# A change to a kernel

A Trainium2 kernel in raw Bass. Each change is traced through the code before it is run; then its result is given, and at the end why.

## The inputs

From the reference program:

~~~python
D_MODEL = 1024
BATCH = 1
SEQ = 1024
DEPTH = 1
DEC_BATCH = 8
DEC_SEQ = 4
PAST_LEN = 256
PAGE_SIZE = 128
HEAD_DIM = 64
N_HEADS = D_MODEL // HEAD_DIM
H_A = N_HEADS // 2
H_B = N_HEADS - H_A
KVH_B = 2
GROUP_B = H_B // KVH_B
IDX_HEADS = 8
IDX_DIM = 64
PATTERNS = ((128, 1), (512, 4), (2048, 16))
MAX_WINDOW = 2048
BAND = 128
TOPK_MAX = 256
QBLOCK = 128
ROPE_THETA = 500000.0
ROPE_DIM = HEAD_DIM // 4
D_FF = -(-8 * D_MODEL // (3 * 256)) * 256
EPS = 1e-6
PROJ_SIZES = (H_A * HEAD_DIM, H_A * HEAD_DIM, H_A * HEAD_DIM,
              H_B * HEAD_DIM, KVH_B * HEAD_DIM, KVH_B * HEAD_DIM,
              IDX_HEADS * IDX_DIM, IDX_DIM, IDX_HEADS)
PROJ_WIDTH = sum(PROJ_SIZES)
kernel_name = "hybrid_dilated_dsa_decoder_step"
_drawn_inputs = setup_inputs
def setup_inputs(seed: int = 0) -> dict:
    key = jax.random.key(seed)
    ks = jax.random.split(key, 24)
    f32 = jnp.float32
    n_pages = PAST_LEN // PAGE_SIZE
    n_pool = (5 * DEC_BATCH * n_pages + 3) // 4
    win_buf = min(MAX_WINDOW, PAST_LEN)
    nrm = lambda k, shape, scale=1.0: jax.random.normal(k, shape, f32) * scale
    gain = lambda k, shape: 1.0 + 0.02 * jax.random.normal(k, shape, f32)
    perm = jax.random.permutation(ks[8], n_pool)
    page_table = perm[:DEC_BATCH * n_pages].reshape(DEC_BATCH, n_pages).astype(jnp.int32)
    return {
        "x_prompt": nrm(ks[0], (BATCH, SEQ, D_MODEL)),
        "x_sample": nrm(ks[1], (DEC_BATCH, DEC_SEQ, D_MODEL)),
        "state_win_k": nrm(ks[2], (DEPTH, DEC_BATCH, win_buf, H_A, HEAD_DIM)),
        "state_win_v": nrm(ks[3], (DEPTH, DEC_BATCH, win_buf, H_A, HEAD_DIM)),
        "cache_k": nrm(ks[4], (DEPTH, n_pool, PAGE_SIZE, KVH_B, HEAD_DIM)),
        "cache_v": nrm(ks[5], (DEPTH, n_pool, PAGE_SIZE, KVH_B, HEAD_DIM)),
        "cache_idx_k": nrm(ks[6], (DEPTH, n_pool, PAGE_SIZE, IDX_DIM)),
        "page_table": page_table,
        "c_prompt": nrm(ks[7], (BATCH, D_MODEL)),
        "c_sample": nrm(ks[9], (DEC_BATCH, D_MODEL)),
        "w_ada": nrm(ks[10], (DEPTH, D_MODEL, 6 * D_MODEL), 0.5 * D_MODEL ** -0.5),
        "b_ada": nrm(ks[11], (DEPTH, 6 * D_MODEL), 0.02),
        "norm1_g": gain(ks[12], (DEPTH, D_MODEL)),
        "w_in": nrm(ks[13], (DEPTH, D_MODEL, PROJ_WIDTH), D_MODEL ** -0.5),
        "q_norm_a": gain(ks[14], (DEPTH, HEAD_DIM)),
        "k_norm_a": gain(ks[15], (DEPTH, HEAD_DIM)),
        "q_norm_b": gain(ks[16], (DEPTH, HEAD_DIM)),
        "k_norm_b": gain(ks[17], (DEPTH, HEAD_DIM)),
        "w_out": nrm(ks[18], (DEPTH, D_MODEL, D_MODEL), D_MODEL ** -0.5),
        "norm2_g": gain(ks[19], (DEPTH, D_MODEL)),
        "w_gate_up": nrm(ks[20], (DEPTH, D_MODEL, 2 * D_FF), D_MODEL ** -0.5),
        "w_down": nrm(ks[21], (DEPTH, D_FF, D_MODEL), D_FF ** -0.5),
    }
def setup_inputs(seed=0):
    import zlib
    import numpy as np
    out = dict(_drawn_inputs(seed))
    spreads = {}
    factors = {'norm1_g': 2.882,
     'q_norm_a': 8.0,
     'k_norm_a': 3.037,
     'q_norm_b': 8.0,
     'k_norm_b': 2.856,
     'norm2_g': 8.0}
    for name, (base, spread) in spreads.items():
        noise = np.random.default_rng([zlib.crc32(name.encode()), seed]).standard_normal(out[name].shape)
        drawn = base * np.exp(spread * noise) if base else spread * noise
        out[name] = __import__('jax').numpy.asarray(drawn.astype(out[name].dtype))
    for name, factor in factors.items():
        out[name] = (out[name] * factor).astype(out[name].dtype)
    return out
~~~

## The kernel

This version passes the check below. Parts that the changes do not touch are left out, as marked.

~~~python
from contextlib import ExitStack
import numpy as np
import concourse.bass as bass
from concourse import mybir
F32 = mybir.dt.float32
F32R = mybir.dt.float32r
BF16 = mybir.dt.bfloat16
U32 = mybir.dt.uint32
U8 = mybir.dt.uint8
I32 = mybir.dt.int32
ALU = mybir.AluOpType
ACT = mybir.ActivationFunctionType
AX = mybir.AxisListType
P = 128
D = 1024
KD = D // P
SEQ = 1024
NSEQ = 8
TSEQ = 4
NSAMP = NSEQ * TSEQ
TOK = SEQ + NSAMP
THIRD = TOK // 3
NTILE = SEQ // P
HD = 64
PAST = 256
NEWW = PAST + NSAMP
DFF = 2816
NF = DFF // P
EPS = 1e-6
NEG = -1e30
# ... lines 31 to 33 left out
IDXT = list(range(2, NTILE))
ROPE_H = 8
QA, KA, VA, QB, KB, VB, IQ, IK, IW, PROJ = 0, 512, 1024, 1536, 2048, 2176, 2304, 2816, 2880, 2888
PERS_END = 20480
# ... lines 38 to 103 left out
def build(nc, A):
    T = Tensors(nc)
    ctx = ExitStack()
    with ctx:
        def sem(name):
            return ctx.enter_context(nc.semaphore(name))
        bank = [ctx.enter_context(nc.psum_tensor(f"bank{b}", [P, 512], F32)) for b in range(4)]
        wide = [ctx.enter_context(nc.psum_tensor(f"wide{b}", [P, 1024], F32)) for b in range(2)]
        ident = T.at("ident", [P, P], F32, 0)
# ... lines 113 to 117 left out
        mask_b = T.at("mask_b", [P, 36 * P], BF16, T.end)
        pers = T.end
        assert pers <= PERS_END, pers
        moff = [P * (i * (i + 1) // 2) for i in range(NTILE)]
        S = dict(T=T, sem=sem, bank=bank, wide=wide, ident=ident, causal=causal, ones=ones, modT=modT,
# ... lines 123 to 129 left out
    sem = S["sem"]
# ... lines 131 to 142 left out
    S.update(qn=qn, kn=kn, qst=qst, kst=kst, lst=lst, mask_a=mask_a, qS=qS, kH=kH, kL=kL)
    S.update(mask_in=sem("mask_in"), q_in=[sem(f"q_in{r}") for r in range(2)],
             kv_in=[sem(f"kv_in{r}") for r in range(2)], q_hi=sem("q_hi"), q_lo=sem("q_lo"), k_hi=sem("k_hi"),
             k_lo=sem("k_lo"), filled=sem("filled"), act_out=sem("act_out"), dve_out=sem("dve_out"))
def front(nc, A, S):
    T, sem, bank, wide = S["T"], S["sem"], S["bank"], S["wide"]
    ident, causal, ones, modT, vecT = S["ident"], S["causal"], S["ones"], S["modT"], S["vecT"]
    mask_sb, mask_b, moff = S["mask_sb"], S["mask_b"], S["moff"]
    ROWS = 6
# ... lines 152 to 196 left out
    LB = T.end
# ... lines 198 to 211 left out
    width = [(i + 1) * P for i in IDXT] + [NEWW]
    ioff = [sum(width[:a]) for a in range(7)]
    sco = T.at("sco", [P, sum(width)], F32, T.end)
# ... lines 215 to 232 left out
    sig = T.at("sig", [P, sum(width)], F32, LB)
# ... lines 234 to 240 left out
    BITS = 31
# ... lines 242 to 259 left out
    for c in LATE:
        order.append(c)
# ... lines 262 to 268 left out
    units = [(c, t) for c in range(len(proj)) for t in range(NTILE + 1)]
# ... lines 270 to 280 left out
    FIRST_SPLIT_AT = 4
    FIRST_TURN_AT = 6
    EARLY_SPLIT = 2
# ... lines 284 to 289 stand in the diff
        return kind(u) in ("qa", "ka", "qb", "kv")
    def roped(u):
        return normed(u) or kind(u) in ("iq", "ik")
    def heads(u):
        return {"kv": 2, "ik": 1}.get(kind(u), 4)
    norm_before = [sum(normed(v) for v in range(u)) for u in range(len(units) + 1)]
    rope_before = [sum(roped(v) for v in range(u)) for u in range(len(units) + 1)]
    GAIN = {"qa": 0, "ka": 1, "qb": 2, "kv": 3}
    def stores(u):
        c, t = units[u]
        kd, col, _ = proj[c]
        rows = NSAMP if t == NTILE else P
        tok = slice(t * P, t * P + rows)
        r = []
        if kd in ("qa", "qb"):
            base = col - QA if kd == "qa" else 512 + col - QB
            r = [(A["scr_q"][tok, base:base + 256], 0, 256)]
        elif kd in ("ka", "va"):
# ... lines 308 to 311 left out
            else:
                full = A["win_k_s" if kd == "ka" else "win_v_s"]
                for n in range(NSEQ):
                    d = full[0, n, PAST:PAST + TSEQ, h0:h0 + 4, :].rearrange("t h d -> t (h d)")
# ... lines 316 to 354 left out
    pads = sem("pads_then_rows_then_selections")
# ... lines 356 to 363 left out
    cand_ready = sem("cand_ready")
# ... lines 365 to 404 left out
    with nc.Block() as block:
        @block.sync
        def _(sp):
# ... lines 408 to 415 left out
            sp.dma_start(ident[:], A["ident"]).then_inc(x_in[0], 16)
# ... lines 417 to 722 left out
        def _(act):
            def turned(t):
                rows = P if t < NTILE else NSAMP
                act.wait_ge(x_tr, 2 * t + 1)
                act.activation(xT[:, 0:4, t * P:t * P + rows],
                               x_bank[t % 2][0][:, 0:512].rearrange("p (k n) -> p k n", k=4)[:, :, 0:rows],
                               ACT.Copy).then_inc(x_lowT, 1)
# ... lines 730 to 733 left out
            def ada_evac(a):
# ... lines 735 to 737 left out
                act.activation(modn[:, a % 2, :], ada_bank[a][0][:, 0:WCH], ACT.Copy).then_inc(ada_nat, 1)
            def ada_bias(a):
                act.wait_ge(ada_tr, a + 1)
                for j in range(2):
                    m = 2 * PART[a] + j
                    last = act.activation(modT[:, m, :], ada_bank[a][1][:, 9 * j:9 * j + 9], ACT.Identity,
                                          bias=vecT[:, m:m + 1])
                last.then_inc(ada_done, 1)
            def split_w(n):
# ... lines 747 to 755 left out
                act.activation(whi[:, c % 2, :, 0:w], raw[:, n % 3, :, 0:w], ACT.Copy).then_inc(whi_done, 1)
            def root(u):
                if u >= 0 and normed(u):
                    act.wait_ge(unit_read, u + 1)
                    act.activation(sd[:, u % ROWS, 0:heads(u)], ss[:, u % ROWS, 0:heads(u)], ACT.Sqrt,
                                   scale=1.0 / HD, bias=EPS).then_inc(sd_ready, 1)
            def unit(u):
# ... lines 763 to 766 left out
                if kd == "iq":
                    act.activation(iqn[:, t, col - IQ:col - IQ + 256], src[:, 0:256], ACT.Copy).then_inc(unit_read, 1)
                elif kd == "ik":
# ... lines 770 to 772 left out
                    act.activation(iw[0:rows, t, :], src[0:rows, P - 8:P], ACT.Copy,
                                   scale=float(8 ** -0.5 * HD ** -0.5)).then_inc(unit_read, 1)
                else:
                    if u - NIDX >= ROWS:
                        act.wait_ge(unit_st[u % ROWS], 16 * nst[u - ROWS])
                    last = act.activation(ubuf[:, u % ROWS, :], src[:, 0:256], ACT.Copy)
                    if normed(u):
                        for h in range(heads(u)):
                            cols = slice(h * HD, (h + 1) * HD)
                            last = act.activation(usq[:, u % 4, cols], src[:, cols], ACT.Square,
                                                  accum_out=ss[:, u % ROWS, h:h + 1])
                    last.then_inc(unit_read, 1)
            for step in START:
# ... lines 786 to 790 left out
                elif step == "rs":
                    act.wait_ge(x_ss, NTILE + 1)
                    for rows, c0, c1 in ((P, 0, NTILE), (NSAMP, NTILE, NTILE + 1)):
                        act.activation(xss[0:rows, 1, c0:c1], xss[0:rows, 0, c0:c1], ACT.Sqrt, scale=1.0 / D,
                                       bias=EPS).then_inc(x_ss, 1)
# ... lines 796 to 804 left out
            for th in range(3):
                cols = slice(th * THIRD, min((th + 1) * THIRD, SEQ))
                if th == 2:
                    act.wait_ge(scaled_x, 4)
                    act.activation(xhi[:, :, SEQ:TOK], xnorm[:, :, SEQ:TOK], ACT.Copy).then_inc(xhi_done, 1)
                for k in range(KD):
                    act.wait_ge(xn_ready, th * KD + k + 1)
                    act.activation(xhi[:, k, cols], xnorm[:, k, cols], ACT.Identity,
                                   bias=modT[:, k, 0:1]).then_inc(xhi_done, 1)
            split_w(base + 1)
            def iq_high(h):
                if h >= 2:
                    act.wait_ge(tr_fill, 4 + 2 * (h - 1))
                act.activation((qst[:, h % 2] if h else q0st)[:, :, 0, :], iqn[:, 2:NTILE, h * HD:(h + 1) * HD],
                               ACT.Copy).then_inc(iq_hi, 1)
            def copy_out(x):
                act.wait_ge(tr_fill, x + 1)
                if x < 4:
                    dst = (ikH, ikL)[x // 2][:, (x % 2) * 512:(x % 2) * 512 + 512]
                    act.activation(dst, bank[2 + x % 2][:], ACT.Copy).then_inc(tr_out, 1)
                else:
# ... lines 826 to 828 left out
                    act.activation(iqT[:, h % 2, 512:768], bank[2 + x % 2][:, 0:256], ACT.Copy).then_inc(tr_out, 1)
            for th in range(3):
                act.wait_ge(ikf_mm, th + 1)
                act.activation(ikF[:, th * THIRD:(th + 1) * THIRD],
                               wide[th // 2][:, 512 * (th % 2):512 * (th % 2) + THIRD], ACT.Copy).then_inc(ikf_out, 1)
# ... lines 834 to 837 left out
            for u in range(9, 18):
                unit(u)
                if u == 9 + 4:
                    act.wait_ge(unit_rope, rope_before[9])
                    act.activation(kk[:], ikn[:, 0:NTILE, :].unsqueeze(2).to_broadcast([P, NTILE, 2, HD]),
                                   ACT.Copy).then_inc(ik_split, 1)
# ... lines 844 to 893 left out
            def tally_wide(q):
                act.wait_ge(cand_ready, q + 1)
                for a in (4, 5):
                    last = act.activation(tally[:, ioff[a] - ioff[4]:ioff[a] - ioff[4] + width[a]], sig[:, ioff[a]:ioff[a] + width[a]], ACT.Sign,
                                          bias=cand[:, a:a + 1].bitcast(F32), accum_out=cnt[:, a:a + 1])
                last.then_inc(wide_tally, 1)
            def sample_relu():
# ... lines 901 to 909 stand in the diff
            ns = [n for n in range(ada_at + 3, len(order))]
            turns = []
            for n in ns:
                if n in ada_no:
# ... lines 914 to 916 left out
                    turns.append(ada_no[n])
                else:
# ... lines 919 to 921 left out
                    for t in range(NTILE + 1):
# ... lines 923 to 931 left out
                        if u >= len(units) - (NTILE + 1) + FIRST_TURN_AT:
                            y = t - FIRST_TURN_AT
                            for half, out in enumerate((S["act_out"], S["dve_out"])):
                                act.wait_ge(S["filled"], 2 * y + half + 1)
                                act.activation((S["qS"], S["kH"], S["kL"])[y][0][:, 512 * half:512 * half + 512],
                                               bank[2 + half][:], ACT.Copy).then_inc(out, 1)
                        if u == len(units) - (NTILE + 1) + FIRST_SPLIT_AT:
                            act.wait_ge(S["q_in"][0], 16)
                            act.activation(S["qst"][:, :, 0, :], S["qn"][0][:, :, 0:HD], ACT.Copy).then_inc(S["q_hi"], 1)
                            act.wait_ge(S["kv_in"][0], 16)
                            act.activation(S["kst"][:], S["kn"][0][:, :, 0:HD].unsqueeze(2)
                                           .to_broadcast([P, NTILE, 2, HD]), ACT.Copy).then_inc(S["k_hi"], 1)
                        if t == SAMPLE_AT + 1 and c < len(proj) - 1:
                            act.wait_ge(sx_mm, 2 + c - 2)
                            act.activation(samp[:, (c + 1) % 2, :], bank[3][:, WCH:2 * WCH],
                                           ACT.Copy).then_inc(sx_relu, 1)
                        if u >= len(units) - EARLY_MASKS:
                            put_mask(u - len(units) + EARLY_MASKS)
# ... lines 950 to 953 left out
                        if t == 1 and n + 1 == len(order):
                            load_first_head()
# ... lines 956 to 963 stand in the diff
            pool.memset(xhi[:, :, TOK:1152].bitcast(F32), 0.0)
            pool.memset(cT[:], 0.0)
            pool.memset(xlo[:, :, TOK:1152].bitcast(F32), 0.0).then_inc(pads, 1)
# ... lines 967 to 973 left out
            def split_half(n, half):
                c = proj_no[n]
                k = slice(4 * half, 4 * half + 4)
# ... lines 977 to 979 left out
                if half == 1:
# ... lines 981 to 985 left out
            def rotate(u):
                c, t = units[u]
# ... lines 988 to 1015 left out
                pool.tensor_tensor(x[:, :, 0:16], a_, b_, ALU.add).then_inc(unit_rope, 1)
# ... lines 1017 to 1049 left out
            ns = [n for n in range(ada_at + 3, len(order)) if n not in ada_no]
            for h in range(8):
                if h:
# ... lines 1053 to 1061 stand in the diff
            pool.wait_ge(sx_tr, 3)
            pool.tensor_tensor(xsamp[:], xhi[:, :, SEQ:TOK].bitcast(F32), xlo[:, :, SEQ:TOK].bitcast(F32),
                               ALU.add).then_inc(pads, 1)
            for q, n in enumerate(ns):
                c = proj_no[n]
                for t in range(NTILE + 1):
                    u = c * (NTILE + 1) + t
                    if roped(u):
                        rotate(u)
# ... lines 1071 to 1078 stand in the diff
                        pool.wait_ge(S["k_hi"], 1)
# ... lines 1080 to 1087 stand in the diff
            def link(ins):
                chain[0] += 1
                ins.then_inc(dve, 1)
            def joined():
                v.wait_ge(dve, chain[0])
            def turned(t):
# ... lines 1094 to 1098 left out
            def ada_bias(a):
# ... lines 1100 to 1102 left out
                v.tensor_tensor(modT[:, m:m + 2, :], ada_bank[a][1][:, 0:18].rearrange("p (j n) -> p j n", j=2),
                                vecT[:, m:m + 2].unsqueeze(2).to_broadcast([P, 2, 9]),
                                ALU.add).then_inc(ada_done, 1)
# ... lines 1106 to 1127 left out
            for step in START:
                if step[0] == "x":
                    turned(int(step[1:]))
                elif step == "small":
                    v.wait_ge(small_t, 9)
                    v.wait_ge(pads, 1)
                    v.tensor_copy(cT[:, :, 0:9], bank[0][:, 0:72].rearrange("p (k n) -> p k n", n=9))
                    v.tensor_copy(vecT[:], bank[1][:, 0:64]).then_inc(small_e, 1)
                elif step == "rs":
# ... lines 1137 to 1139 left out
                    v.wait_ge(pads, 1)
# ... lines 1141 to 1145 left out
                elif step[:3] == "ada" and int(step[3:]):
# ... lines 1147 to 1149 left out
                    if a == ada_at // 2:
                        v.wait_ge(ada_done, ada_at // 2)
                        v.scalar_tensor_tensor(out=sc1[:], in0=modT[:, 8:16, :], scalar=1.0,
                                               in1=vecT[:, 48:56].unsqueeze(2).to_broadcast([P, KD, 9]),
                                               op0=ALU.add, op1=ALU.mult).then_inc(scaled_x, 1)
# ... lines 1155 to 1164 left out
            v.tensor_tensor(xs, xs, modT[:, 0:8, 1:9].unsqueeze(3).to_broadcast([P, KD, NSEQ, TSEQ]),
                            ALU.add).then_inc(scaled_x, 1)
# ... lines 1167 to 1194 left out
            for h in range(8):
                for a, i in enumerate(IDXT):
# ... lines 1197 to 1202 left out
                    else:
                        v.wait_ge(ix_acc, n - 5)
                        v.scalar_tensor_tensor(out=dst, in0=relu[:, n % 2, 0:L], scalar=iw[:, i, h:h + 1], in1=dst,
                                               op0=ALU.mult, op1=ALU.add).then_inc(ix_acc, 1)
# ... lines 1207 to 1224 left out
            def sample_row():
                v.wait_ge(sx_sc, 1)
                v.tensor_tensor(sco[0:NSAMP, ioff[6]:ioff[6] + NEWW], bank[2][0:NSAMP, 0:NEWW], valid[:],
                                ALU.add).then_inc(ix_acc, 1)
# ... lines 1229 to 1233 left out
            def tiles():
                for a in range(7):
                    rows = NSAMP if a == 6 else P
                    yield a, rows, ioff[a], width[a]
            steps = []
# ... lines 1239 to 1264 left out
            def orient(first, last):
# ... lines 1266 to 1277 left out
                if last == 7:
                    v.memset(up[:], 0.0).then_inc(cand_ready, 1)
# ... lines 1280 to 1286 left out
            def decide(b):
                v.wait_ge(wide_tally, BITS - b)
# ... lines 1289 to 1294 left out
                if b:
                    v.tensor_scalar(cand[:], cand[:], 1 << (b - 1), None, ALU.bitwise_xor).then_inc(cand_ready, 1)
                    v.wait_ge(cand_ready, BITS + 1 - b)
            def next_up():
                c = cand[:, 4:6].bitcast(F32)
                link(v.scalar_tensor_tensor(out=up[:], in0=c, scalar=0.75 * 2.0 ** -23, in1=c,
                                            op0=ALU.mult, op1=ALU.add))
# ... lines 1302 to 1304 left out
                for a in (4, 5):
                    o, w = ioff[a], width[a]
                    link(v.tensor_scalar(junk[:, joff[a]:joff[a] + w], sig[:, o:o + w], flag[:, a:a + 1], 0.0, ALU.is_ge, ALU.add,
                                         accum_out=cnt[:, a:a + 1]))
            def thresholds():
# ... lines 1310 to 1316 left out
                link(v.tensor_tensor(up[:], up[:], c[:, 4:6], ALU.add))
                joined()
                link(v.tensor_tensor(flag[:], c, sgn[:], ALU.mult))
# ... lines 1320 to 1326 stand in the diff
                link(v.tensor_scalar(sco[0:r, o:o + w], sco[0:r, o:o + w], flag[0:r, a:a + 1], 0.0, ALU.is_gt, ALU.add,
                                     accum_out=cnt[0:r, a:a + 1]))
                link(v.tensor_tensor_scan(sig[0:r, o:o + w], selE[0:r, 0:w], selE[0:r, 0:w], 0.0,
                                          ALU.add, ALU.bypass))
                joined()
                link(v.tensor_tensor(kp[0:r, a:a + 1], tk[0:r, 0, a:a + 1], cnt[0:r, a:a + 1], ALU.subtract))
# ... lines 1333 to 1347 stand in the diff
                while steps and n_steps - len(steps) < -(-n_steps * (slot + 1) // n_slots):
                    steps.pop(0)()
            def scale(u):
                if u >= NIDX and normed(u):
                    nh = heads(u)
                    v.wait_ge(sd_ready, norm_before[u] + 1)
                    v.reciprocal(rs[:, u % ROWS, 0:nh], sd[:, u % ROWS, 0:nh]).then_inc(rs_done, 1)
                    v.wait_ge(rs_done, norm_before[u] + 1)
                    x = ubuf[:, u % ROWS, 0:nh * HD].rearrange("p (h d) -> p h d", d=HD)
                    v.tensor_tensor(x, x, rs[:, u % ROWS, 0:nh].unsqueeze(2).to_broadcast([P, nh, HD]),
                                    ALU.mult).then_inc(unit_norm, 1)
            for n in range(ada_at + 3, len(order)):
                if n in proj_no:
                    for t in range(NTILE + 1):
# ... lines 1362 to 1368 stand in the diff
VALUES_AHEAD = (1, 2, 5, 6)
def attention(nc, A, S):
    T, sem, bank, wide = S["T"], S["sem"], S["bank"], S["wide"]
    ident, mask_b, moff = S["ident"], S["mask_b"], S["moff"]
# ... lines 1373 to 1384 left out
    qS.append(T.at("qS1", [P, SEQ], F32R, SLOT0 + 4 * KD * WCH))
    kH.append(T.at("kH1", [P, SEQ], F32R, T.end))
    assert T.end <= SLOT0 + 8 * KD * WCH
    kL.append(T.at("kL1", [P, SEQ], F32R, SLOT0 + 8 * KD * WCH + 4 * SEQ))
    vS = T.at("vS", [P, 2, NTILE, P], F32R, T.end)
    osum = T.at("osum", [P, 2, 512], F32, T.end)
    pH.append(T.at("pH1", [P, 8, 4, P], F32R, T.end))
    pL.append(T.at("pL1", [P, 8, 4, P], F32R, T.end))
    qn.append(T.at("qn1", [P, NTILE, P], F32, T.end))
    nmax = T.at("nmax", [P, 4], F32, T.end)
    rexp = T.at("rexp", [P, 4, 2, HD], F32, T.end)
    MIXER_A = T.end
# ... lines 1397 to 1400 left out
    qs = T.at("qs_s", [NSAMP, D], F32, MIXER_A)
    kpg = T.at("kpg", [P, NSEQ, KT, P], F32, T.end)
    knew = T.at("knew", [NSAMP, 512 + P], F32, S["pers"])
# ... lines 1404 to 1412 left out
    S.update(headsel2=headsel, pick2=pick, expand2=expand)
    vw = T.at("vw", [P, NSEQ, KT, 512], F32, PERS_END + 8 * KD * TOK + 5 * 1024)
    S.update(vw=vw, v_in=sem("s_v_in"))
    ld = sem("s_load")
    kv_pg = sem("s_kv_pages")
    S.update(loaded=MIXER_A, kpg=kpg, qs=qs, knew=knew, vnew=vnew, pages=pages, ld=ld, kv_pg=kv_pg)
# ... lines 1419 to 1485 left out
    fbank, after, group_after = [], [], {}
# ... lines 1487 to 1503 left out
        S[x] for x in ("mask_in", "q_in", "kv_in", "q_hi", "q_lo", "k_hi", "k_lo", "filled", "act_out", "dve_out")]
    st_copy = sem("st_copy")
    small_in = sem("pages_and_selections_in")
    S.update(small_in=small_in)
# ... lines 1508 to 1518 left out
    with nc.Block() as block:
        @block.sync
        def _(sp):
# ... lines 1522 to 1553 left out
            loads += [(knew[:, 512:640], A["k_s"][0].rearrange("n t h d -> (n t) (h d)")),
                      (vnew[:, 512:640], A["v_s"][0].rearrange("n t h d -> (n t) (h d)"))]
            for n in range(NSEQ):
                r = slice(n * TSEQ, (n + 1) * TSEQ)
                loads.append((knew[r, 0:512], A["win_k_s"][0, n, PAST:PAST + TSEQ].rearrange("t h d -> t (h d)")))
                loads.append((vnew[r, 0:512], A["win_v_s"][0, n, PAST:PAST + TSEQ].rearrange("t h d -> t (h d)")))
# ... lines 1560 to 1575 left out
        @block.gpsimd
        def _(pool):
            pool.memset(pH[0][:, 3, 2, :].bitcast(F32), 0.0)
# ... lines 1579 to 1589 stand in the diff
                    pool.tensor_copy(kst[:], kn[r][:, :, cols].unsqueeze(2).to_broadcast([P, NTILE, 2, HD])
                                     ).then_inc(k_hi, 1)
            def high_v(h):
                if vbuild(h):
                    hi, _ = halves(h)
                    r, cols = ksrc(h)
                    wait_kv(pool, h)
# ... lines 1597 to 1606 stand in the diff
                    pool.tensor_tensor(lst[:], kn[r][:, :, cols].unsqueeze(2).to_broadcast([P, NTILE, 2, HD]),
                                       kst[:].bitcast(F32), ALU.subtract).then_inc(k_lo, 1)
            def low_v(h):
# ... lines 1610 to 1615 left out
            def widen(u):
                p, g = divmod(u, 2)
                pool.wait_ge(inverse, u + 1)
                if u:
                    pool.wait_ge(filled, fills.index(("r", (u - 1) // 2, (u - 1) % 2)) + 1)
                pool.tensor_copy(rexp[:], rinv[:, 2 * p:2 * p + 2, 4 * g:4 * g + 4]
# ... lines 1622 to 1629 stand in the diff
                    widen(h - 3)
                    widen(h - 2)
                high_v(h)
# ... lines 1633 to 1648 left out
        def _(pe):
# ... lines 1650 to 1655 left out
            def fill(x):
# ... lines 1657 to 1659 left out
                if kind == "p":
                    i = a % NTILE
                    last = min(4 * b + 4, i + 1)
# ... lines 1663 to 1679 left out
            def scores(n):
                h, i = divmod(n, NTILE)
                if i == 0:
                    last = head_fills[h][-1] + 1
                    pe.wait_ge(act_out, act_before[last])
                    pe.wait_ge(dve_out, dve_before[last])
# ... lines 1686 to 1694 left out
            def values(h, g, j):
                nj = 4 * g + 4
                if j == 0:
                    last = step_fills[NTILE * h + 4 * g + 3][-1] + 1
                    pe.wait_ge(act_out, act_before[last])
                    pe.wait_ge(dve_out, dve_before[last])
# ... lines 1701 to 1724 left out
        def _(act):
            def high_v(h):
                if vbuild(h):
# ... lines 1728 to 1730 left out
                    act.activation(vS[:, h % 2, :, hi], vn[r][:, :, cols], ACT.Copy).then_inc(v_hi, 1)
            def evac(x):
# ... lines 1733 to 1737 left out
                if kind == "p":
# ... lines 1739 to 1743 left out
                    act.activation(pH[g][:, 4 * b:4 * b + nb, i % 4, :],
                                   src[:, 0:nb * P].rearrange("p (j n) -> p j n", n=P), ACT.Copy).then_inc(act_out, 1)
                else:
                    stack_out(act, x)
            def stack_out(e, x):
                kind, h, half = fills[x]
# ... lines 1750 to 1754 left out
                e.activation(dst[r][:, 512 * half:512 * half + 512], bank[fbank[x]][:], ACT.Copy).then_inc(act_out, 1)
            act.wait_ge(zeroed, 1)
            for n in range(LAST):
# ... lines 1758 to 1760 left out
                if 1 <= n <= NSTEP:
# ... lines 1762 to 1766 left out
                    act.activation(prob[:, m % RING, 0:L], smx[:, m % 2, 0:L], ACT.Exp, scale=-1.0,
                                   bias=nmax[:, m % 4:m % 4 + 1],
# ... lines 1769 to 1771 left out
                for h, g, j in value_work[n]:
                    if j == 4 * g + 3:
# ... lines 1774 to 1777 left out
                        act.activation(osum[hi, g, :], bank[g][lo, :], ACT.Copy).then_inc(o_low, 1)
        @block.vector
        def _(v):
# ... lines 1781 to 1811 left out
            for n in range(LAST):
                h, i = divmod(n, NTILE)
                if n < NSTEP:
# ... lines 1815 to 1819 left out
                    v.tensor_tensor_reduce(smx[:, n % 2, 0:L], wide[n % 2][:, 0:L], mask, -(HD ** -0.5), 3e38,
                                           ALU.add, ALU.min, nmax[:, n % 4:n % 4 + 1]).then_inc(s_max, 1)
# ... lines 1822 to 1828 left out
                for h, g, j in value_work[n]:
                    if j == 4 * g + 3:
                        hi, _ = halves(h)
                        v.wait_ge(o_low, 2 * h + g + 1)
                        v.tensor_tensor(oT[hi, h // 2, 512 * g:512 * g + 512], bank[g][hi, :], osum[hi, g, :],
                                        ALU.add).then_inc(o_out, 1)
def sample_attention(nc, A, S):
    T, sem, bank, wide = S["T"], S["sem"], S["bank"], S["wide"]
    ident, mask_sb, oT = S["ident"], S["mask_sb"], S["oT"]
    KT = PAST // P
    qs, knew, vnew, kpg, pages, ld, kv_pg = [S[x] for x in ("qs", "knew", "vnew", "kpg", "pages", "ld", "kv_pg")]
    ahi = T.at("ahi", [P, KD, TOK], F32R, PERS_END + 4 * KD * TOK)
    olo = T.at("olo", [P, KD, TOK], F32R, PERS_END)
    qa = T.at("qa_blk", [P, 4, NSEQ, 8, TSEQ], F32, PERS_END + 8 * KD * TOK)
    qb = T.at("qb_blk", [P, NSEQ, 8, TSEQ], F32, T.end)
# ... lines 1844 to 1846 left out
    mask = T.at("mask_s4", [P, 4, NEWW], F32, T.end)
    smx = T.at("smx_s", [P, 4, NEWW], F32, T.end)
    pr = T.at("pr_s", [P, 4, NEWW], F32, T.end)
# ... lines 1850 to 1856 left out
    kTa = T.at("kTa", [P, 4, 4, NEWW], F32, T.end)
    kTb = T.at("kTb", [P, 4, NEWW], F32, T.end)
# ... lines 1859 to 1863 left out
    n_pool = A["cache_k"].shape[1]
    assert T.end <= S["loaded"]
# ... lines 1866 to 1872 stand in the diff
    ke_a = sem("s_k_placed_act")
    mm_m = sem("s_mask_mm")
# ... lines 1875 to 1890 left out
    S.update(ahi=ahi, olo=olo, ow=ow, owh=owh, owl=owl, ow_in=ow_in, o_hi=o_hi, o_lo=o_lo, ow_hi=ow_hi, ow_lo=ow_lo)
    def third(t):
        return slice(t * THIRD, (t + 1) * THIRD)
    with nc.Block() as block:
        @block.sync
        def _(sp):
            def load_window(n):
                if n >= 3:
                    sp.wait_ge(kt, 2 + 3 * (n - 2))
# ... lines 1900 to 1915 left out
        def _(pool):
            pool.memset(qa[:], 0.0)
            pool.memset(qb[:], 0.0).then_inc(zero, 1)
# ... lines 1919 to 1933 left out
        def _(pe):
            pe.wait_ge(ld, S["n_ld"])
# ... lines 1936 to 1946 stand in the diff
                pe.matmul(wide[g][:, 0:NEWW], expand[:, g, :], mask_sb[:], start=True, stop=True).then_inc(mm_m, 1)
            pe.wait_ge(kv_pg, 16 * KT * NSEQ)
            for n in range(NSEQ):
# ... lines 1950 to 1957 stand in the diff
                    for c in range(4):
# ... lines 1959 to 1964 stand in the diff
                if n % 4 < 3:
# ... lines 1966 to 1972 stand in the diff
                        pe.matmul(wide[g][32 * n4:32 * n4 + 32, 0:NEWW],
                                  qa[:, c, 4 * g + n4].rearrange("p h t -> p (h t)"),
                                  kTa[:, n4, c, :], start=(c == 0), stop=(c == 3))
                for n4 in range(4):
                    mm = pe.matmul(wide[g][32 * n4:32 * n4 + 32, 512:512 + NEWW],
                                   qb[:, 4 * g + n4].rearrange("p h t -> p (h t)"),
                                   kTb[:, n4, :], start=True, stop=True)
                mm.then_inc(sc, 1)
            def turn(q):
# ... lines 1982 to 1986 left out
                for a in range(3):
                    w = P if a < 2 else NSAMP
                    mm = pe.transpose(b[0:w, a * P:(a + 1) * P], pr[:, x, a * P:a * P + w], ident[:])
# ... lines 1990 to 2029 left out
        def _(act):
            def exponential(q):
                x = ORDER[q]
# ... lines 2033 to 2038 stand in the diff
            for n in range(NSEQ):
                act.wait_ge(kt, 4 + 3 * n)
                if n >= 4:
                    act.wait_ge(sc, 1)
                act.activation(kTa[:, n % 4, :, P:2 * P],
                               bank[3][:].rearrange("p (c n) -> p c n", c=4), ACT.Copy).then_inc(ke_a, 1)
                for k in (2 * (n % 4), 2 * (n % 4) + 1):
                    act.activation(ahi[:, k, third(n // 4)], oT[:, k, third(n // 4)], ACT.Copy).then_inc(o_hi, 1)
# ... lines 2047 to 2050 left out
            for d in range(2):
                act.wait_ge(ow_in[d], 16)
                act.activation(owh[:, d], ow[:, d], ACT.Copy).then_inc(ow_hi, 1)
# ... lines 2054 to 2074 stand in the diff
                g, c0 = x % 2, 512 * (x // 2)
                v.wait_ge(sc, 1 + g)
                if q == 0:
# ... lines 2078 to 2080 left out
                v.tensor_tensor_reduce(smx[:, x, :], wide[g][:, c0:c0 + NEWW], mask[:, x, :], -(HD ** -0.5), 3e38,
                                       ALU.add, ALU.min, nmax[:, x:x + 1]).then_inc(mx, 1)
# ... lines 2083 to 2088 left out
            def scaled(q):
# ... lines 2090 to 2099 left out
                else:
                    for a in range(2):
# ... lines 2102 to 2104 left out
                        last = v.scalar_tensor_tensor(out=out, in0=src, scalar=rsum[:, x:x + 1], in1=heads,
                                                      op0=ALU.mult, op1=ALU.mult)
                    last.then_inc(oe, 1)
            for n in range(NSEQ):
                v.wait_ge(kt, 3 + 3 * n)
                if n >= 4:
                    v.wait_ge(sc, 1)
                v.tensor_copy(kTa[:, n % 4, :, 0:P],
                              bank[2][:].rearrange("p (c n) -> p c n", c=4)).then_inc(ke, 1)
                v.wait_ge(kt, 2 + 3 * (n + 1))
                v.tensor_copy(kTb[:, n % 4, 0:PAST], bank[1][:, 0:PAST]).then_inc(ke, 1)
# ... lines 2116 to 2129 left out
def back(nc, A, S):
    T, sem, bank, wide = S["T"], S["sem"], S["bank"], S["wide"]
    ident, ones, modT, vecT, oT = S["ident"], S["ones"], S["modT"], S["vecT"], S["oT"]
# ... lines 2133 to 2201 left out
    with nc.Block() as block:
# ... lines 2203 to 2336 left out
        def _(act):
# ... lines 2338 to 2377 left out
            def normed_high(th, ks):
                cols = slice(th * THIRD, min((th + 1) * THIRD, SEQ))
                for k in ks:
                    act.wait_ge(xn_a, th * KD + k + 1)
                    act.activation(ahi[:, k, cols], xn[:, k, cols], ACT.Identity,
                                   bias=modT[:, 24 + k, 0:1]).then_inc(xn_hi, 1)
            def root(th):
                act.wait_ge(ssq, th + 1)
                act.activation(rstd[:, third(th)], pb[4 + th][:, 0:THIRD], ACT.Sqrt, scale=1.0 / D,
                               bias=EPS).then_inc(rs_a, 1)
# ... lines 2388 to 2624 left out
~~~

## The check

Each version is built for the chip and then run in the instruction-level simulator with its race detector on. The run must end, and the outputs must be finite and agree with the reference within bounds. A version can fail by a data race, a semaphore race, a deadlock, NaN or inf, wrong values, a read of memory that it has not written, or a refusal by the build. The simulator fills memory that was never written with NaN and refuses most reads of bytes that still belong to an earlier tile.

## Change 1, to the kernel above

~~~diff
--- before.py
+++ after.py
@@ -284,6 +284,7 @@
     SPLIT_AT = 2
     SAMPLE_AT = 4
     EARLY_MASKS = 3
+    PICKS = (6, 0, 1, 2, 3, 4, 5)
     def kind(u):
         return proj[units[u][0]][0]
     def normed(u):
@@ -901,9 +902,10 @@
                 for g in range(2):
                     act.wait_ge(sx_mm, g + 1)
                     act.activation(rlS[:, g, :], wide[1][:, 512 * g:512 * g + NEWW], ACT.Relu).then_inc(sx_relu, 1)
-            def put_mask(a):
+            def put_mask(y):
+                a = PICKS[y]
                 r, o, w = (NSAMP if a == 6 else P), ioff[a], width[a]
-                act.wait_ge(pads, 3 + a)
+                act.wait_ge(pads, 3 + y)
                 dst = mask_sb[:] if a == 6 else mask_b[:, moff[IDXT[a]]:moff[IDXT[a]] + w]
                 act.activation(dst, sig[0:r, o:o + w], ACT.Copy, scale=-NEG, bias=NEG)
             act.wait_ge(ik_out, 32)
@@ -956,8 +958,12 @@
             root(len(units) - 1)
             for a in turns:
                 ada_bias(a)
-            for a in range(EARLY_MASKS, 7):
-                put_mask(a)
+            for y in range(EARLY_MASKS, 6):
+                put_mask(y)
+            for half in range(2):
+                act.wait_ge(cand_ready, BITS + 8 + half)
+                o, m, w = ioff[5] + half * width[5] // 2, moff[IDXT[5]] + half * width[5] // 2, width[5] // 2
+                act.activation(mask_b[:, m:m + w], sig[:, o:o + w], ACT.Copy, scale=-NEG, bias=NEG)
         @block.gpsimd
         def _(pool):
             pool.memset(ones[:], 1.0)
@@ -1053,9 +1059,10 @@
                     iq_low(h)
                 if h == EARLY_SPLIT:
                     split_w(ns[0])
-            def selected(a):
+            def selected(y):
+                a = PICKS[y]
                 r, o, w = (NSAMP if a == 6 else P), ioff[a], width[a]
-                pool.wait_ge(cand_ready, BITS + 1 + a)
+                pool.wait_ge(cand_ready, BITS + 1 + y)
                 pool.tensor_tensor(sig[0:r, o:o + w], sig[0:r, o:o + w], sco[0:r, o:o + w], ALU.add).then_inc(pads, 1)
             pool.wait_ge(ik_out, 32)
             pool.wait_ge(ix_mm, 48)
@@ -1071,8 +1078,8 @@
                     if t in (SPLIT_AT, SPLIT_AT + 1) and q + 1 < len(ns):
                         split_half(ns[q + 1], t - SPLIT_AT)
                     if u == len(units) - (NTILE + 1) + FIRST_SPLIT_AT:
-                        for a in range(EARLY_MASKS):
-                            selected(a)
+                        for y in range(EARLY_MASKS):
+                            selected(y)
                         pool.wait_ge(S["q_hi"], 1)
                         pool.tensor_tensor(S["qst"][:, :, 1, :], S["qn"][0][:, :, 0:HD],
                                            S["qst"][:, :, 0, :].bitcast(F32), ALU.subtract).then_inc(S["q_lo"], 1)
@@ -1080,8 +1087,8 @@
                         pool.tensor_tensor(S["lst"][:], S["kn"][0][:, :, 0:HD].unsqueeze(2)
                                            .to_broadcast([P, NTILE, 2, HD]), S["kst"][:].bitcast(F32),
                                            ALU.subtract).then_inc(S["k_lo"], 1)
-            for a in range(EARLY_MASKS, 7):
-                selected(a)
+            for y in range(EARLY_MASKS, 6):
+                selected(y)
         @block.vector
         def _(v):
             chain = [0]
@@ -1320,7 +1327,9 @@
                 link(v.tensor_scalar(up[:], up[:], -1.0, None, ALU.mult))
                 joined()
                 link(v.tensor_tensor(flag[:, 4:6], up[:], sgn[:, 4:6], ALU.mult))
-            def select(a, r, o, w):
+            def select(y):
+                a = PICKS[y]
+                r, o, w = (NSAMP if a == 6 else P), ioff[a], width[a]
                 joined()
                 link(v.tensor_scalar(selE[0:r, 0:w], sco[0:r, o:o + w], flag[0:r, a:a + 1], None, ALU.is_equal))
                 joined()
@@ -1333,15 +1342,19 @@
                 joined()
                 v.scalar_tensor_tensor(out=sig[0:r, o:o + w], in0=sig[0:r, o:o + w], scalar=kp[0:r, a:a + 1],
                                        in1=selE[0:r, 0:w], op0=ALU.is_le, op1=ALU.mult).then_inc(cand_ready, 1)
-                v.wait_ge(cand_ready, BITS + 1 + a)
+                v.wait_ge(cand_ready, BITS + 1 + y)
+                if y == 6:
+                    for half in range(2):
+                        c = slice(o + half * w // 2, o + (half + 1) * w // 2)
+                        v.tensor_tensor(sig[:, c], sig[:, c], sco[:, c], ALU.add).then_inc(cand_ready, 1)
             steps += [causal_scores, lambda: count_positive(0, 3), lambda: count_positive(3, 5),
                       lambda: count_positive(5, 6), sample_row, signs, lambda: orient(0, 2), lambda: orient(2, 4),
                       lambda: orient(4, 5), lambda: orient(5, 7)]
             for b in range(BITS - 1, -1, -1):
                 steps += [count, lambda b=b: decide(b)]
             steps += [next_up, thresholds]
-            for args in tiles():
-                steps.append(lambda args=args: select(*args))
+            for y in range(7):
+                steps.append(lambda y=y: select(y))
             n_steps, n_slots = len(steps), NSLOT
             assert n_steps == NSTEPS
             def search(slot):
@@ -1362,7 +1375,8 @@
                         u = proj_no[n] * (NTILE + 1) + t
                         if u - NIDX >= SEARCH_FROM:
                             search(u - NIDX - SEARCH_FROM)
-                        scale(u - 1)
+                        scale(u - 2)
+            scale(len(units) - 2)
             scale(len(units) - 1)
             assert not steps
             joined()
@@ -1579,11 +1593,12 @@
             pool.memset(pL[0][:, 3, 2, :].bitcast(F32), 0.0)
             pool.memset(pH[1][:, 7, 2, :].bitcast(F32), 0.0)
             pool.memset(pL[1][:, 7, 2, :].bitcast(F32), 0.0).then_inc(zeroed, 1)
-            def highs(h):
+            def high_q(h):
                 wait_q(pool, h)
                 pool.wait_ge(filled, head_fills[h - 1][-1] + 1)
                 pool.tensor_copy(qst[:, :, 0, :], qn[(h // 2) % 2][:, :, HD * (h % 2):HD * (h % 2) + HD]
                                  ).then_inc(q_hi, 1)
+            def high_k(h):
                 if kbuild(h):
                     r, cols = ksrc(h)
                     wait_kv(pool, h)
@@ -1597,10 +1612,11 @@
                     if h >= 2:
                         pool.wait_ge(o_mm, 2 * (h - 1))
                     pool.tensor_copy(vS[:, h % 2, :, hi], vn[r][:, :, cols]).then_inc(v_hi, 1)
-            def lows(h):
+            def low_q(h):
                 pool.wait_ge(q_hi, h + 1)
                 pool.tensor_tensor(qst[:, :, 1, :], qn[(h // 2) % 2][:, :, HD * (h % 2):HD * (h % 2) + HD],
                                    qst[:, :, 0, :].bitcast(F32), ALU.subtract).then_inc(q_lo, 1)
+            def low_k(h):
                 r, cols = ksrc(h)
                 if kbuild(h):
                     pool.wait_ge(k_hi, kb_before[h] + 1)
@@ -1622,8 +1638,14 @@
                                  .rearrange("p h t -> p t h").unsqueeze(3).to_broadcast([P, 4, 2, HD])
                                  ).then_inc(widened, 1)
             for h in range(1, NH):
-                highs(h)
-                lows(h)
+                high_q(h)
+                if h == 1:
+                    low_q(h)
+                    high_k(h)
+                else:
+                    high_k(h)
+                    low_q(h)
+                low_k(h)
                 if h == 1:
                     low_v(0)
                 if h >= 3 and h % 2:
@@ -1866,7 +1888,6 @@
     ldc = sem("s_consts")
     k_in = [sem(f"s_k_in{r}") for r in range(3)]
     zero = sem("s_zero")
-    qt = sem("s_q_turned")
     qe = sem("s_q_placed")
     kt = sem("s_k_turned")
     ke = sem("s_k_placed")
@@ -1936,11 +1957,11 @@
             for c in range(4):
                 pe.transpose(bank[0][:, c * 32:c * 32 + 32], qs[:, c * P:(c + 1) * P], ident[0:NSAMP, 0:NSAMP])
             for c in range(4):
-                mm = pe.transpose(bank[0][:, 128 + c * 32:160 + c * 32], qs[:, 512 + c * P:512 + (c + 1) * P],
+                mm = pe.transpose(bank[1][:, c * 32:c * 32 + 32], qs[:, 512 + c * P:512 + (c + 1) * P],
                                   ident[0:NSAMP, 0:NSAMP])
-            mm.then_inc(qt, 1)
             for c in range(5):
-                mm = pe.transpose(bank[1][:, c * 32:c * 32 + 32], knew[:, c * P:(c + 1) * P], ident[0:NSAMP, 0:NSAMP])
+                turned = bank[0][:, 128 + c * 32:160 + c * 32] if c < 4 else bank[1][:, 128:160]
+                mm = pe.transpose(turned, knew[:, c * P:(c + 1) * P], ident[0:NSAMP, 0:NSAMP])
             mm.then_inc(kt, 2)
             pe.wait_ge(small_in, 64)
             for g in range(2):
@@ -1950,8 +1971,8 @@
                 g = n // 4
                 pe.wait_ge(k_in[n % 3], 16 * (n // 3 + 1))
                 for a in range(KT):
-                    if a == 0:
-                        pe.wait_ge(ke, max(1, 2 * n))
+                    if n and a == 0:
+                        pe.wait_ge(ke, 2 * n)
                     elif n:
                         pe.wait_ge(ke_a, n)
                     b = bank[2 + a]
@@ -1959,6 +1980,8 @@
                         mm = pe.transpose(b[:, c * P:(c + 1) * P], kw[:, n % 3, a, c * P:(c + 1) * P], ident[:])
                     mm.then_inc(kt, 1)
                 pe.wait_ge(ke, 1 + 2 * n)
+                if n == 0:
+                    pe.wait_ge(qe, 2)
                 for a in range(KT):
                     mm = pe.transpose(bank[1][:, a * P:(a + 1) * P], kpg[:, n, a, :], ident[:])
                 mm.then_inc(kt, 1)
@@ -1966,7 +1989,7 @@
                     continue
                 pe.wait_ge(ke, 3 + 2 * n)
                 pe.wait_ge(ke_a, n + 1)
-                pe.wait_ge(qe, 1)
+                pe.wait_ge(qe, 2)
                 pe.wait_ge(me, 2)
                 for c in range(4):
                     for n4 in range(4):
@@ -2033,6 +2056,16 @@
                 act.wait_ge(mx, q + 1)
                 act.activation(pr[:, x, :], smx[:, x, :], ACT.Exp, scale=-1.0, bias=nmax[:, x:x + 1],
                                accum_out=lsum[:, x:x + 1]).then_inc(ex, 1)
+            act.wait_ge(zero, 1)
+            act.wait_ge(kt, 2)
+            for h in range(8):
+                c, half = h % 4, h // 4
+                act.activation(qb[HD * half:HD * half + HD, :, h, :],
+                               bank[1][HD * half:HD * half + HD, c * 32:c * 32 + 32]
+                               .rearrange("p (n t) -> p n t", t=TSEQ), ACT.Copy)
+            for r in range(4):
+                last = act.activation(kTb[:, r, PAST:NEWW], bank[1][:, 128:160], ACT.Copy)
+            last.then_inc(qe, 1)
             for g in range(2):
                 act.wait_ge(mm_m, g + 1)
                 act.activation(mask[:, 2 + g, :], wide[g][:, 0:NEWW], ACT.Copy).then_inc(me, 1)
@@ -2054,21 +2087,14 @@
         @block.vector
         def _(v):
             v.wait_ge(zero, 1)
-            v.wait_ge(qt, 1)
+            v.wait_ge(kt, 2)
             for h in range(8):
                 c, half = h // 2, h % 2
-                v.tensor_copy(qa[HD * half:HD * half + HD, c, :, h, :],
+                last = v.tensor_copy(qa[HD * half:HD * half + HD, c, :, h, :],
                               bank[0][HD * half:HD * half + HD, c * 32:c * 32 + 32].rearrange("p (n t) -> p n t", t=TSEQ))
-            for h in range(8):
-                c, half = h % 4, h // 4
-                last = v.tensor_copy(qb[HD * half:HD * half + HD, :, h, :],
-                                     bank[0][HD * half:HD * half + HD, 128 + c * 32:160 + c * 32]
-                                     .rearrange("p (n t) -> p n t", t=TSEQ))
             last.then_inc(qe, 1)
-            v.wait_ge(kt, 2)
             for r in range(4):
-                v.tensor_copy(kTa[:, r, :, PAST:NEWW], bank[1][:, 0:128].rearrange("p (c n) -> p c n", c=4))
-                last = v.tensor_copy(kTb[:, r, PAST:NEWW], bank[1][:, 128:160])
+                last = v.tensor_copy(kTa[:, r, :, PAST:NEWW], bank[0][:, 128:256].rearrange("p (c n) -> p c n", c=4))
             last.then_inc(ke, 1)
             def largest(q):
                 x = ORDER[q]
~~~

### Trace

1. The diff in order.
   - `PICKS = (6, 0, 1, 2, 3, 4, 5)` is new. `put_mask`, `selected` and `select` take a position `y` and look up tile `a`.
   - ACT's tail masks y = 3..5, then tile 5 in two halves on `cand_ready`.
   - Pool drops its seventh add on `sig`/`sco`. DVE does it in halves, raising `cand_ready` twice.
   - DVE calls `scale(u - 2)` in place of `scale(u - 1)`, plus `scale(len(units) - 2)` at the end.
   - In attention, Pool's `highs`/`lows` split into `high_q`, `high_k`, `low_q`, `low_k`.
   - In sample attention, `qt` goes. The second q transposes move to `bank[1]` columns 0:128, and four of the key transposes to `bank[0]` columns 128:256. ACT fills `qb` and the new columns of `kTb`. PE's waits on `ke` and `qe` change.

2. Does `cand_ready` still count right? `orient(5, 7)` raises it to 1. `decide(30)` raises it to 2 and waits for `BITS + 1 - 30` = 2. `decide(1)` gives 31, and `decide(0)` adds nothing. Select y = 0 makes 32 = `BITS + 1 + 0`, y = 3 makes 35, y = 6 makes 38. The two half adds then make 39 and 40. ACT waits for `BITS + 8 + half`, 39 and 40. Every printed increment is DVE's, so the values match.

3. Does `pads` still count right? The memset gives 1, `xsamp` gives 2, and `selected(y)` gives 3 + y up to 8. `put_mask(y)` waits for `3 + y`: y = 0 at 3, y = 5 at 8. The old ninth increment is gone, and its printed waiter (a = 6) is gone too. Other users of `pads` in the omitted lines cannot be checked.

4. Are all tiles covered once? Early y = 0..2 are tiles 6, 0, 1, and late y = 3..5 are 2, 3, 4. `PICKS[6]` is 5, with width 1024 and halves of 512 columns. Its destination is `moff[7]` = 128·28 = 3584, ending at 4608 = 36·128, exactly the end of `mask_b`. Tile 6 keeps `r = NSAMP` and `mask_sb`. Every tile is masked once.

5. Can the DVE half add race with the last select? The final `scalar_tensor_tensor` increments to 38, and `v.wait_ge(cand_ready, BITS + 1 + y)` stands before the adds. The `is_gt` write to `sco` was joined earlier. The halves touch disjoint columns, so ACT reading half 0 at 39 does not meet DVE writing half 1. Pool no longer touches tile 5. `selE` reuse across selects is closed by the same wait, whatever the tile order.

6. Does `scale` visit each unit once? The printed loop covers the units of the projections from `ada_at + 3` on. Starting from `NIDX`, its first two calls name index units, which the `u >= NIDX` test skips. Iteration len-1 scales len-3, and the tail scales len-2 and len-1. `rs_done` and `unit_norm` keep their order. The start value is in omitted lines. Before the change the loop had to begin at or below `NIDX` + 1 with each unit covered, and one unit later only adds an earlier index at the start.

7. Can the later scale deadlock? ACT's `unit(u)` waits for the stores of u - 6, which need `scale(u - 6)`, now DVE iteration u - 4. A DVE search at iteration k may wait for ACT's `tally_wide`. Through those stores, a cycle needs ACT's tally to lie at least four units ahead of k; before, five. The placement of `tally_wide` is in omitted lines, as is `NSLOT`. Pool's `rotate(u)` now waits for DVE iteration u + 2. Its `split_half` at t = 3 then depends on DVE iteration t = 5, inside the same nine-unit chunk, so PE can still supply ACT up to t = 8 without the next chunk's weights. A small lead stays free; the exact lead is unseen.

8. Last chunk: `load_first_head` on ACT at t = 1 may need stores of earlier chunks, and DVE at t = 1 calls `scale` only after `search`. That search needs only tallies ACT issues; whether one sits behind the load is in the omitted lines. Pool at t = 4 waits for three selects, which need DVE to run on. After the bits are decided, the selects need no ACT. ACT's `put_mask(0)` at t = 6 waits for Pool at t = 4, which needs at most the scale at DVE t = 6, fed by a root for t = 4. No printed line closes a circle.

9. Attention Pool order. For h >= 2 the sequence is `high_q, high_k, low_q, low_k`, as before. For h = 1, `low_q` comes before `high_k`. `low_q(1)` waits for `q_hi` 2, raised by `high_q(1)` just before; it reads `qn` and `qst`, not `kst`. `high_k(1)` still follows `high_q`'s wait on `filled`, so `kst` is not overwritten early. `low_k` keeps its wait `k_hi`. `low_k` also computes `r, cols` itself, so no name is missing.

10. Sample banks. PE writes q heads to `bank[0]` 0:128 and `bank[1]` 0:128, keys c = 0..3 to `bank[0]` 128:256, and c = 4 to `bank[1]` 128:160, then `kt` += 2. DVE and ACT both wait for `kt` 2. DVE reads only `bank[0]`, ACT only `bank[1]`. The Trainium skill's PSUM page makes two engines on one bank and quadrant a collision; this split keeps them apart. ACT reads PSUM and writes fp32 SBUF, both allowed.

11. Is `bank[1]` overwritten too early? For n = 0, PE waits for `ke` 1 and, newly, `qe` 2. DVE and ACT each raise `qe` once, so 2 needs both. ACT's `qb` and `kTb` activations precede its increment, and the Trainium skill states ScalarE is strict FIFO. Page transposes for n = 0 follow.

12. Is dropping the wait on `ke` at n = 0, a = 0 safe? PE now writes `bank[2]` while DVE may read `bank[0]` and ACT `bank[1]`; these are distinct banks. For n = 1, `wait_ge(ke, 2)`: the initial key copy gives 1, and the `kTa` copy of n = 0 gives 2. For n = 7, 14 equals the `kTa` copy of n = 6. `bank[1]` at n waits for 1 + 2n, the `kTb` copy of n - 1. These match.

13. Is `qb` written after its zeroing, and read complete? ACT waits for `zero` 1, raised on Pool's `qb` memset. The score matmuls wait for `qe` 2, covering `qa`, `qb` and the new part of `kTb`; `ke` covers `kTa`'s new part. DVE writes `kTb` columns 0:256 and ACT 256:288, disjoint. ACT's start depends only on Pool and PE's first transposes, while PE needs ACT's `qe` only afterwards. No cycle.

14. Values: `qb` keeps c = h % 4, half = h // 4 from the same transposed columns. `kTa` receives key columns c = 0..3 and `kTb` c = 4, as before.

15. Weighing: no printed line yields a fault. The riskiest new access is PE's overwrite of `bank[1]` with pages for n = 0 while ACT could still read, closed by `pe.wait_ge(qe, 2)`. The remaining doubt is a cycle through the later `scale` and unseen tally placement. The forecast is a pass.

Verdict before the run: it passes the check (chance of passing: 82 in 100).

### Result

The version passed the check.

## Why change 1 passed

A near version failed with a data race:

~~~text
PsumBankConflict: PSUM bank conflict (core 0): DVE READ(bank0) and the earlier Activation READ(bank0) both use PSUM bank 0, partitions 0-31, and nothing orders them: the earlier instruction is Activation instruction #1106 and engine DVE is only synchronized with Activation instructions through #1105.
Prior Instruction I-13407 : ACT Activation wait:S[s_q_turned]>=1 out=[dt.float32@qb_blk_12824_set:[[256, 64], [32, 8], [1, 4]]] in=[dt.float32@bank0_set+128:[[512, 64], [1, 32]], 0, 1, 0] func=ActivationFunctionType.Copy 
[cut]
~~~

From that version to this one (the hunks that bear on the fault; one other is left out):

~~~diff
--- before.py
+++ after.py
@@ -1959,9 +1958,9 @@
                 pe.transpose(bank[0][:, c * 32:c * 32 + 32], qs[:, c * P:(c + 1) * P], ident[0:NSAMP, 0:NSAMP])
             for c in range(4):
-                mm = pe.transpose(bank[0][:, 128 + c * 32:160 + c * 32], qs[:, 512 + c * P:512 + (c + 1) * P],
+                mm = pe.transpose(bank[1][:, c * 32:c * 32 + 32], qs[:, 512 + c * P:512 + (c + 1) * P],
                                   ident[0:NSAMP, 0:NSAMP])
-            mm.then_inc(qt, 1)
             for c in range(5):
-                mm = pe.transpose(bank[1][:, c * 32:c * 32 + 32], knew[:, c * P:(c + 1) * P], ident[0:NSAMP, 0:NSAMP])
+                turned = bank[0][:, 128 + c * 32:160 + c * 32] if c < 4 else bank[1][:, 128:160]
+                mm = pe.transpose(turned, knew[:, c * P:(c + 1) * P], ident[0:NSAMP, 0:NSAMP])
             mm.then_inc(kt, 2)
             pe.wait_ge(small_in, 64)
@@ -2059,11 +2058,10 @@
                                accum_out=lsum[:, x:x + 1]).then_inc(ex, 1)
             act.wait_ge(zero, 1)
-            act.wait_ge(qt, 1)
+            act.wait_ge(kt, 2)
             for h in range(8):
                 c, half = h % 4, h // 4
                 act.activation(qb[HD * half:HD * half + HD, :, h, :],
-                               bank[0][HD * half:HD * half + HD, 128 + c * 32:160 + c * 32]
+                               bank[1][HD * half:HD * half + HD, c * 32:c * 32 + 32]
                                .rearrange("p (n t) -> p n t", t=TSEQ), ACT.Copy)
-            act.wait_ge(kt, 2)
             for r in range(4):
                 last = act.activation(kTb[:, r, PAST:NEWW], bank[1][:, 128:160], ACT.Copy)
@@ -2090,5 +2088,5 @@
         def _(v):
             v.wait_ge(zero, 1)
-            v.wait_ge(qt, 1)
+            v.wait_ge(kt, 2)
             for h in range(8):
                 c, half = h // 2, h % 2
@@ -2096,7 +2094,6 @@
                               bank[0][HD * half:HD * half + HD, c * 32:c * 32 + 32].rearrange("p (n t) -> p n t", t=TSEQ))
             last.then_inc(qe, 1)
-            v.wait_ge(kt, 2)
             for r in range(4):
-                last = v.tensor_copy(kTa[:, r, :, PAST:NEWW], bank[1][:, 0:128].rearrange("p (c n) -> p c n", c=4))
+                last = v.tensor_copy(kTa[:, r, :, PAST:NEWW], bank[0][:, 128:256].rearrange("p (c n) -> p c n", c=4))
             last.then_inc(ke, 1)
             def largest(q):
~~~

The place most easily broken is the sample setup, where the change moves the `qb` and `kTb` fills to ACT while DVE still fills `qa` and `kTa`. The two engines now run side by side, and both read PSUM.

The near version left both sets of q transposes in `bank[0]`, and before reading it both engines waited only for `zero` 1 and `qt` 1, neither of which orders one after the other. Its message names an Activation READ into `qb_blk` from `bank0_set+128` and a DVE READ of bank 0, with nothing ordering them. The DVE instruction is cut off; it is likely one of the `qa` copies. The columns were disjoint and both accesses were reads, yet the message counts bank and partitions. The Trainium skill's PSUM page states the same rule: ScalarE and VectorE on one bank and quadrant collide, reads included. `bank[1]` was also shared there, by `kTa` and `kTb` (no message shown).

This version sends the second q transposes to `bank[1][:, c * 32:c * 32 + 32]` and chooses `turned` so that keys c < 4 land in `bank[0]` and c = 4 in `bank[1]`. DVE then reads only bank 0 and ACT only bank 1, both after `kt` 2, which follows the last of these transposes. Before pages overwrite bank 1, PE waits for `qe` 2, which needs both engines.

The trace in hindsight. The forecast was right. Step 10 decided it: it gives bank 0 to DVE and bank 1 to ACT and cites the collision rule. Step 15 ranks PE's overwrite of `bank[1]` as riskier, while the near run broke on two reads of one bank; both are closed.

Steps 3, 6, 7 and 8 rested partly on left-out lines: other users of `pads`, the loop's start relative to `NIDX`, the placement of `tally_wide`, and the waits in `load_first_head`. The pass settles, for the simulator, that the later `scale(u - 2)` closes no cycle and that the counts of `pads` and `cand_ready` hold. Chip behaviour was not run.

To carry over. When PSUM copies are split between ScalarE and VectorE to run in parallel, list the bank and quadrant each engine reads between synchronisations: disjoint columns and read-only access do not help, so each engine needs its own bank, or its own quadrants of it, or an ordering.
